# A change to a kernel

A Trainium2 kernel in Tile. Each change is traced through the code before it is run; then its result is given, and at the end why.

## The inputs

From the reference program:

~~~python
D_MODEL = 1024
BATCH = 1
SEQ = 512
DEPTH = 2
HEAD_DIM = 64
GRID_W = 64
ROPE_THETA = 10000.0
NORM_EPS = 1e-6
NEG_INF = -1e30
A_Q_HEADS = 8
A_KV_HEADS = 2
A_RADIUS = 128
B_PAIRS = ((128, 1), (512, 4), (2048, 16))
B_HEADS_PER_GROUP = 2
B_HEADS = B_HEADS_PER_GROUP * len(B_PAIRS)
C_HEADS = 4
C_QK_DIM = 32
C_V_DIM = 2 * C_QK_DIM
C_Q_BLOCK = 128
D_HEADS = 4
NA_ROWS = 8
NA_COLS = 16
D_MLP = 4 * D_MODEL
N_BRANCHES = 4
A_Q_COLS = A_Q_HEADS * HEAD_DIM
A_KV_COLS = A_KV_HEADS * HEAD_DIM
B_COLS = B_HEADS * HEAD_DIM
C_QK_COLS = C_HEADS * 2 * C_QK_DIM
C_V_COLS = C_HEADS * C_V_DIM
D_COLS = D_HEADS * HEAD_DIM
GATE_COLS = N_BRANCHES * D_MODEL
IN_SPLITS = (A_Q_COLS, A_KV_COLS, A_KV_COLS, B_COLS, B_COLS, B_COLS,
             C_QK_COLS, C_QK_COLS, C_V_COLS, D_COLS, D_COLS, D_COLS, GATE_COLS)
IN_COLS = sum(IN_SPLITS)
A_OUT = A_Q_HEADS * HEAD_DIM
B_OUT = B_HEADS_PER_GROUP * HEAD_DIM
C_OUT = C_HEADS * C_V_DIM
D_OUT = D_HEADS * HEAD_DIM
def setup_inputs(seed: int = 0) -> dict:
    key = jax.random.key(seed)
    ks = jax.random.split(key, 19)
    f32 = jnp.float32
    nrm = lambda kk, shape, sc: jax.random.normal(kk, shape, f32) * sc
    gain = lambda kk, shape: 1.0 + 0.02 * jax.random.normal(kk, shape, f32)
    return {
        "x": nrm(ks[0], (BATCH, SEQ, D_MODEL), 1.0),
        "attn_norm_g": gain(ks[1], (DEPTH, D_MODEL)),
        "w_in": nrm(ks[2], (DEPTH, D_MODEL, IN_COLS), D_MODEL ** -0.5),
        "a_qk_norm_g": gain(ks[3], (DEPTH, 2, HEAD_DIM)),
        "a_sink": nrm(ks[4], (DEPTH, A_Q_HEADS), 0.5),
        "b_qk_norm_g": gain(ks[5], (DEPTH, 2, HEAD_DIM)),
        "c_qk_norm_g": gain(ks[6], (DEPTH, 2, C_QK_DIM)),
        "c_lambda": nrm(ks[7], (DEPTH, 4, C_QK_DIM), 0.1),
        "c_subln_g": gain(ks[8], (DEPTH, C_V_DIM)),
        "d_qk_norm_g": gain(ks[9], (DEPTH, 2, HEAD_DIM)),
        "d_rel_bias": nrm(ks[10], (DEPTH, D_HEADS, 2 * NA_ROWS - 1, 2 * NA_COLS - 1), 0.1),
        "w_branch_a": nrm(ks[11], (DEPTH, A_OUT, D_MODEL), A_OUT ** -0.5),
        "w_branch_b": nrm(ks[12], (DEPTH, B_OUT, D_MODEL), B_OUT ** -0.5),
        "w_branch_c": nrm(ks[13], (DEPTH, C_OUT, D_MODEL), C_OUT ** -0.5),
        "w_branch_d": nrm(ks[14], (DEPTH, D_OUT, D_MODEL), D_OUT ** -0.5),
        "w_out": nrm(ks[15], (DEPTH, D_MODEL, D_MODEL), D_MODEL ** -0.5),
        "mlp_norm_g": gain(ks[16], (DEPTH, D_MODEL)),
        "w_up": nrm(ks[17], (DEPTH, D_MODEL, D_MLP), D_MODEL ** -0.5),
        "w_down": nrm(ks[18], (DEPTH, D_MLP, D_MODEL), D_MLP ** -0.5),
    }
def setup_inputs(seed=0):
    import zlib
    import numpy as np
    out = dict(_drawn_inputs(seed))
    spreads = {}
    factors = {'attn_norm_g': 2.954,
     'a_qk_norm_g': 8.0,
     'a_sink': 8.0,
     'b_qk_norm_g': 8.0,
     'c_qk_norm_g': 4.511,
     'c_subln_g': 5.106,
     'd_qk_norm_g': 8.0,
     'd_rel_bias': 6.527}
    for name, (base, spread) in spreads.items():
        noise = np.random.default_rng([zlib.crc32(name.encode()), seed]).standard_normal(out[name].shape)
        drawn = base * np.exp(spread * noise) if base else spread * noise
        out[name] = __import__('jax').numpy.asarray(drawn.astype(out[name].dtype))
    for name, factor in factors.items():
        out[name] = (out[name] * factor).astype(out[name].dtype)
    return out
~~~

## The kernel

This version passes the check below. Parts that the changes do not touch are left out, as marked.

~~~python
import math
from contextlib import ExitStack
import numpy as np
import concourse.bass as bass
import concourse.tile as tile
from concourse import mybir
from concourse.masks import make_identity
F32 = mybir.dt.float32
F32R = mybir.dt.float32r
I32 = mybir.dt.int32
AF = mybir.ActivationFunctionType
ALU = mybir.AluOpType
AX = mybir.AxisListType
PSUM = bass.MemoryType.PSUM
DRAM = bass.MemoryType.DRAM
P = 128
S = 512
NT = S // P
D = 1024
KD = D // P
DEPTH = 2
MLP = 4096
EPS = 1e-6
BIG = 1e30
TOP = 3.0e38
RSQRT_MAGIC = float(0x5F3759DF)
A_Q, A_K, A_V = 0, 512, 640
B_Q, B_K, B_V = 768, 1152, 1536
C_Q, C_K, C_V = 1920, 2176, 2432
D_Q, D_K, D_V = 2688, 2944, 3200
GATES = 3456
class Weights:
    def __init__(self):
        self.units = []
        self.size = 0
    def add(self, layer, name, k0, kk, segs):
        n = sum(w for _, w in segs)
        off = self.size
        self.units.append((off, layer, name, k0, kk, tuple(segs), n))
        self.size += P * kk * n
        return off, n
    def pack(self, mats):
        flat = np.empty(self.size, np.float32)
        for off, layer, name, k0, kk, segs, n in self.units:
            rows = mats[name][layer][k0 * P:(k0 + kk) * P].reshape(kk, P, -1)
            dst = flat[off:off + P * kk * n].reshape(P, kk, n)
            c = 0
            for s, w in segs:
                dst[:, :, c:c + w] = rows[:, :, s:s + w].transpose(1, 0, 2)
                c += w
        return flat
TOTAL_W = DEPTH * (D * 7552 + (512 + 128 + 256 + 256) * D + D * D + 2 * D * MLP)
NSTACK, NV, NPROB, NPT, NYS = 6, 3, 9, 5, 13
NQK = 4
CHAIN = 9.0
NPOOL = 5
NQS = 2
EVAC = 'act'
NLO, NHI, NRAW = 4, 4, 3
NLEFT, NRIGHT, NSPLIT = 3, 6, 2
BACKLOG = 1.0
STREAM = "D0 gD1 D1 A0 A1 gD2 zD2 gD0 zD0 zD1 B0 B1 B2 gA0 zA0 gA2 C0 zA2 gA1 zA1 C1 gB1 zB1 gC1 gB2 gB0 zB0 zB2 gC0 zC1 zC0 gC2 zC2"
class Job:
    def __init__(self, left):
        self.left = left
class Pair:
    def __init__(self, scored, done):
        self.turn, self.left, self.scored, self.done = 0, 2, scored, done
class Plan:
    def __init__(self):
        self.t = {"pe": 0.0, "dve": 0.0, "act": 0.0, "pool": 0.0}
        self.tasks = []
        self.free = {}
    def use(self, engine, us):
        self.t[engine] = max(self.t[engine], self.t["pe"]) + us
    def take(self, what, n=1):
        self.free[what] -= n
        assert self.free[what] >= 0, what
    def give(self, what, n=1):
        self.free[what] += n
    def has(self, what, n=1):
        return lambda: self.free[what] >= n
    def add(self, priority, gen):
        self.tasks.append([priority, len(self.tasks), gen, 0.0])
        self.tasks.sort(key=lambda x: (x[0], x[1]))
    def run(self):
        while self.tasks:
            best, wake = None, None
            for x in self.tasks:
                if callable(x[3]):
                    if x[3]():
                        best = x
                        break
                elif x[3] <= self.t["pe"]:
                    best = x
                    break
                else:
                    wake = x[3] if wake is None else min(wake, x[3])
            if best is None:
                assert wake is not None, "the plan cannot go on"
                self.t["pe"] = wake
                continue
            try:
                got = next(best[2])
            except StopIteration:
                self.tasks.remove(best)
                continue
            if callable(got):
                best[3] = got
            else:
                late = max(0.0, max(self.t["dve"], self.t["act"]) - self.t["pe"])
                best[3] = self.t["pe"] + BACKLOG * late + got if got else 0.0
def size(ap):
    n = 1
    for d in ap.shape[1:]:
        n *= d
    return n
def lambda_init(layer):
    return 0.8 - 0.6 * math.exp(-0.3 * layer)
class Net:
    def __init__(self, ctx, tc, ins, out, depth=DEPTH):
# ... lines 122 to 126 left out
        pool = lambda name, bufs, **kw: ctx.enter_context(tc.tile_pool(name=name, bufs=bufs, **kw))
        self.const = pool("const", 1)
        self.hp = pool("hp", 1)
        self.wp = pool("wp", 1)
        self.mm = pool("mm", 3, space=PSUM)
# ... lines 132 to 134 left out
    def setup(self):
        nc, c, I = self.nc, self.const, self.ins
        self.ident = c.tile([P, P], F32, name="ident")
        make_identity(nc, self.ident)
        self.ident_r = c.tile([P, P], F32R, name="ident_r")
        nc.vector.tensor_copy(self.ident_r, self.ident)
        self.rope64n = c.tile([P, 2, NT, 32], F32, name="rope64n")
        self.rope32n = c.tile([P, 2, NT, 16], F32, name="rope32n")
        nc.sync.dma_start(self.rope64n, I["rope64n"])
        nc.sync.dma_start(self.rope32n, I["rope32n"])
        self.blk = c.tile([P, 2], F32, name="blk")
# ... lines 146 to 148 left out
    def balanced_copy(self, out, in_):
        self.turn ^= 1
        if self.turn:
            self.nc.scalar.copy(out, in_)
        else:
            self.nc.vector.tensor_copy(out, in_)
    def act(self, n):
        self.plan.use("act", 0.06 + n / 1230)
    def dve(self, n, fast=False):
        self.plan.use("dve", 0.07 + n / (1920 if fast else 960))
    def pe(self, n):
        self.plan.t["pe"] += n / 2400
    def split(self, hi, lo, src):
        self.nc.scalar.copy(hi, src)
        self.nc.vector.tensor_tensor(lo, src, hi.bitcast(F32), op=ALU.subtract)
        self.act(size(src))
        self.dve(size(src))
    def transpose(self, out, in_):
        short = in_.dtype == F32R
        self.nc.tensor.transpose(out, in_, self.ident_r if short else self.ident)
        self.pe(128 if short else 256)
    def rsqrt(self, pool, ss, n, scale, tag, eng=None):
        nc = self.nc
        eng = eng or nc.gpsimd
        y = pool.tile([P, n], F32, name=f"rs_y_{tag}", tag=f"rs_y_{tag}")
        v = pool.tile([P, n], F32, name=f"rs_v_{tag}", tag=f"rs_v_{tag}")
        w = pool.tile([P, n], F32, name=f"rs_w_{tag}", tag=f"rs_w_{tag}")
        nc.vector.tensor_scalar(v, ss, scale, EPS, op0=ALU.mult, op1=ALU.add)
        nc.vector.tensor_scalar(y.bitcast(I32), v.bitcast(I32), -0.5, RSQRT_MAGIC, op0=ALU.mult, op1=ALU.add)
        for _ in range(3):
# ... lines 179 to 183 left out
    def unit(self, layer, name, k0, kk, segs):
        nc = self.nc
        off, n = self.W.add(layer, name, k0, kk, segs)
        raw = self.wp.tile([P, kk, n], F32, name="w_raw", tag="w_raw", bufs=NRAW)
        hi = self.wp.tile([P, kk, n], F32R, name="w_hi", tag="w_hi", bufs=NHI)
        lo = self.wp.tile([P, kk, n], F32R, name="w_lo", tag="w_lo", bufs=NLO)
# ... lines 190 to 195 left out
        return hi, lo
    def chunk(self, layer, name, k0, kt, segs, order=None):
        n = sum(w for _, w in segs)
        kk = max(1, min(kt, 768 // n))
        while kt % kk:
            kk -= 1
        got = []
        starts = range(0, kt, kk)
        if order:
            starts = sorted(starts, key=lambda k: max(order.index(k + j) for j in range(kk)))
        for k in starts:
            hi, lo = self.unit(layer, name, k0 + k, kk, segs)
            got += [(k + j, hi[:, j, :], lo[:, j, :]) for j in range(kk)]
        return got
    @staticmethod
    def col_chunks(start, total):
        c, left = start, total
        while left:
            w = 384 if left >= 384 else left
            yield c, w
            c += w
            left -= w
    def mm3(self, ps, st, mv, first, last):
        nc = self.nc
        nc.tensor.matmul(ps, st[0], mv[0], start=first, stop=False)
        nc.tensor.matmul(ps, st[0], mv[1], start=False, stop=False)
        nc.tensor.matmul(ps, st[1], mv[0], start=False, stop=last)
        self.pe(3 * size(mv[0]))
    def tm_steps(self, ps, act, toks, units):
        for i, (k, hi, lo) in enumerate(units):
            self.mm3(ps, (act[0][:, k, toks], act[1][:, k, toks]), (hi, lo), i == 0, i == len(units) - 1)
            if i % 2:
                yield 0
    def fm_steps(self, ps, act, units, c0, toks=slice(0, S)):
        for i, (k, hi, lo) in enumerate(units):
            self.mm3(ps, (hi[:, c0:c0 + P], lo[:, c0:c0 + P]), (act[0][:, k, toks], act[1][:, k, toks]),
                     i == 0, i == len(units) - 1)
            if i % 2:
                yield 0
    def tm_group(self, *args):
        for _ in self.tm_steps(*args):
            pass
    def fm_group(self, *args):
        for _ in self.fm_steps(*args):
            pass
    def squares(self, pool, x, ms):
        junk = pool.tile([P, x.shape[1]], F32, name="norm_sq", tag="norm_sq", bufs=1)
        self.nc.scalar.activation(junk, x, AF.Square, scale=D ** -0.5, accum_out=ms)
    def load_gain(self, pool, gain):
        g = pool.tile([P, D], F32, name="norm_g", tag="norm_g", bufs=1)
        self.nc.sync.dma_start(g, gain.partition_broadcast(P))
        return g
    def norm(self, pool, X, ms, g):
        nc = self.nc
        hi = self.hp.tile([P, KD, S], F32R, name="h_hi", tag="h_hi")
        lo = self.hp.tile([P, KD, S], F32R, name="h_lo", tag="h_lo")
        stt = nc.vector.scalar_tensor_tensor
        for t in range(NT):
            small = lambda name: pool.tile([P, 1], F32, name=name, tag=name, bufs=4)
            v, vh, y, w = small("norm_v"), small("norm_vh"), small("norm_y"), small("norm_w")
            nc.vector.tensor_scalar(v, ms[t][0], EPS, None, op0=ALU.add)
            for part in ms[t][1:]:
                nc.vector.tensor_tensor(v, v, part, op=ALU.add)
            nc.vector.tensor_scalar(y.bitcast(I32), v.bitcast(I32), -0.5, RSQRT_MAGIC, op0=ALU.mult, op1=ALU.add)
            nc.vector.tensor_scalar_mul(vh, v, -0.5)
            for _ in range(3):
                stt(w, y, y, vh, op0=ALU.mult, op1=ALU.mult)
                stt(y, w, 1.5, y, op0=ALU.add, op1=ALU.mult)
            for half in range(2):
                cs = slice(half * S, half * S + S)
                h = pool.tile([P, S], F32, name="norm_h", tag="norm_h", bufs=4)
                stt(h, X[t][:, cs], y, g[:, cs], op0=ALU.mult, op1=ALU.mult)
                ps = self.sps.tile([P, 4, P], F32, name="tp", tag="s")
                for j in range(4):
                    self.transpose(ps[:, j, :], h[:, j * P:(j + 1) * P])
                self.split(hi[:, half * 4:half * 4 + 4, t * P:(t + 1) * P],
                           lo[:, half * 4:half * 4 + 4, t * P:(t + 1) * P], ps)
        return hi, lo
    def load_gains(self, pool, layer):
        nc, I = self.nc, self.ins
        self.gain = {}
        for m, dh in (("a", 64), ("b", 64), ("c", 32), ("d", 64)):
            t = pool.tile([P, 2, dh], F32, name=f"gain_{m}", bufs=1)
# ... lines 279 to 281 left out
        self.sink = pool.tile([P, 8], F32, name="sink", bufs=1)
        nc.sync.dma_start(self.sink, I["a_sink"][layer].partition_broadcast(P))
        self.nsink = pool.tile([P, 8], F32, name="nsink", bufs=1)
        nc.vector.tensor_scalar_mul(self.nsink, self.sink, -1.0)
        lam = pool.tile([P, 4, 32], F32, name="lam", bufs=1)
        nc.sync.dma_start(lam.rearrange("p a d -> p (a d)"),
                          I["c_lambda"][layer].rearrange("a d -> (a d)").partition_broadcast(P))
        pr = pool.tile([P, 2, 32], F32, name="lam_pr", bufs=1)
        nc.vector.tensor_tensor(pr, lam[:, 0:4:2, :], lam[:, 1:4:2, :], op=ALU.mult)
        sm = pool.tile([P, 2], F32, name="lam_sm", bufs=1)
        nc.vector.tensor_reduce(sm, pr, axis=AX.X, op=ALU.add)
        ex = pool.tile([P, 2], F32, name="lam_ex", bufs=1)
        nc.scalar.activation(ex, sm, AF.Exp)
        self.nlam = pool.tile([P, 1], F32, name="nlam", bufs=1)
        nc.vector.tensor_tensor(self.nlam, ex[:, 1:2], ex[:, 0:1], op=ALU.subtract)
        nc.vector.tensor_scalar(self.nlam, self.nlam, -lambda_init(layer), None, op0=ALU.add)
        self.subln = pool.tile([P, 1], F32, name="subln", bufs=1)
        for half in range(2):
# ... lines 300 to 302 left out
    def rope_tables(self, pool, m, cs):
# ... lines 304 to 306 left out
        cg = pool.tile([P, NT, 2, dh], F32, name="cg", tag="cg", bufs=1)
        sg = pool.tile([P, NT, 2, dh], F32, name="sg", tag="sg", bufs=1)
# ... lines 309 to 319 left out
    def flat_gain(self, pool):
        g = self.gain["d"]
        t = pool.tile([P, 2, 64], F32, name="dgain", bufs=1)
        self.nc.vector.tensor_scalar_mul(t[:, 0, :], g[:, 0, :], -(64 ** -0.5))
        self.nc.vector.tensor_copy(t[:, 1, :], g[:, 1, :])
        return t
    def qk_norm(self, pool, ps, t, nq, nk, dh, rope=None, flat=None):
        nc = self.nc
        nh = nq + nk
        n = nh * dh
        hf = dh // 2
        qn = pool.tile([P, nh, dh], F32, name="qk_n", tag="qk_n", bufs=NQK)
        nc.scalar.copy(qn, ps[:, 0:n].rearrange("p (h d) -> p h d", d=dh))
        sq = pool.tile([P, nh, dh], F32, name="qk_sq", tag="qk_sq", bufs=2)
# ... lines 334 to 336 left out
        ss = pool.tile([P, nh], F32, name="qk_ss", tag="qk_ss", bufs=2)
# ... lines 338 to 357 left out
    def halves(self, pool, o, nq, nk, dh):
# ... lines 359 to 361 left out
        if dh == 64:
            b = pool.tile([P, nq + 2 * nk, 2 * dh], F32R, name="qk_s", tag="qk_s", bufs=NQS)
# ... lines 364 to 370 left out
        else:
            b = pool.tile([P, nq + nk, 3 * dh], F32R, name="qk_s", tag="qk_s", bufs=NQS)
# ... lines 373 to 376 left out
        for hi, one, lo, src_hi, src_lo in todo:
# ... lines 378 to 382 left out
    def project(self, pool, layer, job, order, segs, nq, nk, dh, rope=None, flat=None, plain=False, vcols=True):
        nc, plan = self.nc, self.plan
        nh = nq + nk
# ... lines 386 to 395 left out
        job.slots = count
# ... lines 397 to 401 left out
        units = self.chunk(layer, "in", 0, KD, segs)
        stacks = [pool.tile([P, 2, S], F32 if plain else F32R, name="stack", tag="stack", bufs=NSTACK) for _ in range(count)]
        at = {x: stacks[i // 2][0:rows, i % 2, :] for i, x in enumerate(blocks)}
# ... lines 405 to 413 left out
        if vcols:
            vt = pool.tile([P, NT, 4, 64], F32 if plain else F32R, name="v", tag="v", bufs=NV)
# ... lines 416 to 419 left out
        for t in range(NT):
            toks = slice(t * P, (t + 1) * P)
            tm_width = width if order != "col" else n
            ps = self.mm.tile([P, S], F32, name="mm", tag="mm")
# ... lines 424 to 436 left out
        if vcols and order == "col":
            ps = self.mm.tile([P, S], F32, name="mm", tag="mm")
# ... lines 439 to 442 left out
    def turn_heads(self, job, stacks, os, t, blocks, rows, order):
        yield CHAIN
        for s, st in enumerate(stacks):
            tp = self.sps.tile([P, 2, 2, P], os[0].dtype, name="tp", tag="s")
# ... lines 447 to 466 left out
    def evacuate(self, out, in_):
        if EVAC == "act" or EVAC == "bal" and self.plan.t["act"] <= self.plan.t["dve"]:
            self.nc.scalar.copy(out, in_)
            self.act(size(in_))
        else:
            self.nc.vector.tensor_copy(out, in_)
            self.dve(size(in_))
    def turn_values(self, pool, job, ps, vt):
        v_t = pool.tile([P, S], F32, name="v_t", tag="pt", bufs=NPT)
        self.nc.scalar.copy(v_t.rearrange("p (b g e) -> p g b e", b=4, e=4), ps.rearrange("p (g b e) -> p g b e", b=4, e=4))
        yield 0.5
        tp = self.sps.tile([P, NT, P], F32, name="tp", tag="s")
        for t in range(NT):
            self.transpose(tp[:, t, :], v_t[:, t * P:(t + 1) * P])
        for v in range(2):
            src = tp.rearrange("p t (h d) -> p t h d", d=64)[:, :, v, :]
            self.split(vt[:, :, 3 * v, :], vt[:, :, 1 + v, :], src)
        job.left -= 1
        yield 0
    def drop_heads(self, job, n=None):
        n = job.slots if n is None else n
        self.plan.give("stack", n)
        job.slots -= n
    def drop_values(self, job):
        self.plan.give("v", job.vslots)
    def scores(self, ps, q, ks, qc, kc):
        for i, k in enumerate(ks):
            self.nc.tensor.matmul(ps, q[:, qc], k[:, kc], start=i == 0, stop=i == len(ks) - 1)
            self.pe(size(ps))
    def values(self, pool, yp, prob_of, blocks, vt, half, first, last):
        nc = self.nc
        mm = nc.tensor.matmul
        queue = []
        def turn(kb, qbs):
            n = len(qbs) * P
            tp = self.sps.tile([P, S], F32, name="tp", tag="s")
            for i, qb in enumerate(qbs):
                self.transpose(tp[:, i * P:(i + 1) * P], prob_of(qb, kb))
            hi = pool.tile([P, S], F32R, name="pt_hi", tag="pt", bufs=NPT)
            lo = pool.tile([P, S], F32R, name="pt_lo", tag="pt", bufs=NPT)
            self.split(hi[:, 0:n], lo[:, 0:n], tp[:, 0:n])
            queue.append((kb, qbs[0] * P, n, hi, lo))
        def product(start, end):
            kb, q0, n, hi, lo = queue.pop(0)
            v = vt[:, kb, 2 * half:2 * half + 2, :].rearrange("p a d -> p (a d)")
            o = yp[:, q0:q0 + n]
            mm(o, v, hi[:, 0:n], start=start, stop=False, skip_group_check=True)
            mm(o, v, lo[:, 0:n], start=False, stop=end, skip_group_check=True)
            self.pe(2 * n)
# ... lines 516 to 521 left out
    def y_tiles(self, pool):
        return (pool.tile([P, S], F32R, name="y_hi", tag="ys", bufs=NYS),
                pool.tile([P, S], F32R, name="y_lo", tag="ys", bufs=NYS))
    def gather(self, pool, yp, y, half):
        here, there = (slice(64 * h, 64 * h + 64) for h in (half, 1 - half))
        rest = pool.tile([P, S], F32, name="y_rest", tag="prob2", bufs=1)
        self.nc.scalar.copy(rest[here, :], yp[there, :])
        self.nc.vector.tensor_tensor(y[here, :], yp[here, :], rest[here, :], op=ALU.add)
        self.act(S)
        self.dve(S)
    def may_store(self, m):
        return lambda: self.plan.free["ys"] >= 2
    def store(self, pool, m, src, back=lambda x: x):
        self.plan.take("ys", 2)
        self.need_y[m] -= 2
        y = self.y_tiles(pool)
        self.split(back(y[0]), back(y[1]), src)
        self.ys[m].append(y)
    def local_head(self, pool, m, pair, jobs, q, k, vt, mask_of, sink, half, back=None):
# ... lines 541 to 545 left out
        negm = pool.tile([P, NT], F32, name="negm", tag="negm", bufs=3)
        den = pool.tile([P, NT], F32, name="den", tag="den", bufs=3)
        probs = []
        for b in range(NT):
            k0, k1 = max(0, b - 1), min(NT, b + 2)
            n = (k1 - k0) * P
            sp = self.sps.tile([P, S], F32, name="s", tag="s")
            self.scores(sp[:, 0:n], q, k, slice(b * P, (b + 1) * P), slice(k0 * P, k1 * P))
            pr = pool.tile([P, S], F32, name="prob", tag="prob", bufs=NPROB)
# ... lines 555 to 567 left out
        if sink is not None:
            es = pool.tile([P, NT], F32, name="es", tag="es", bufs=2)
            nc.scalar.activation(es, negm, AF.Exp, bias=self.sink[:, sink:sink + 1])
            nc.vector.tensor_tensor(den, den, es, op=ALU.add)
        rd = pool.tile([P, NT], F32, name="rden", tag="rden", bufs=3)
        nc.vector.reciprocal(rd, den)
        for b, (pr, k0, n) in enumerate(probs):
# ... lines 575 to 579 left out
        yp = self.yps.tile([P, S], F32, name="y", tag="y")
        if half == 0:
            pair.turn += 0.5
        at = lambda qb, kb: probs[qb][0][:, (kb - probs[qb][1]) * P:(kb - probs[qb][1] + 1) * P]
# ... lines 584 to 586 left out
        if half == 0:
            yield plan.has("prob")
            plan.take("prob")
            pair.y = pool.tile([P, S], F32, name="y_sum", tag="prob", bufs=NPROB)
# ... lines 591 to 601 left out
    def mixer_a(self, pool, layer):
        nc, plan = self.nc, self.plan
        memo = {}
        def rope():
            if "r" not in memo:
                memo["r"] = self.rope_tables(pool, "a", self.rope64n)
            return memo["r"]
        order = [0, 4, 1, 5, 2, 6, 3, 7]
        jobs = [Job(2 + 1), Job(2 + 1)]
        chunks = [
            self.project(pool, layer, jobs[0], "nat", [(A_Q + 64 * h, 64) for h in order[:2]] + [(A_K, 128), (A_V, 128)],
                         2, 2, 64, rope),
            self.project(pool, layer, jobs[1], "nat", [(A_Q + 64 * h, 64) for h in order[2:]], 6, 0, 64, rope, vcols=False),
        ]
        def mask_of():
            if "m" not in memo:
                memo["m"] = pool.tile([P, 384], F32, name="mask_a", tag="mask", bufs=1)
                nc.sync.dma_start(memo["m"], self.ins["mask_a"])
            mask = memo["m"]
            return lambda b, k0: mask[:, (k0 - b + 1) * P:(min(NT, b + 2) - b + 1) * P]
        for p in range(4):
            def scored(p=p):
                self.drop_heads(jobs[1 if p else 0], 1)
                if p == 3:
                    self.drop_heads(jobs[0])
# ... lines 627 to 631 left out
    def mixer_d(self, pool, layer):
        nc, plan, I = self.nc, self.plan, self.ins
        flat = self.flat_gain(pool)
        jobs = [Job(2 + 1), Job(2 + 1)]
        chunks = []
        for p in range(2):
# ... lines 638 to 640 left out
            def mask_of(half, p=p, pair=pair):
                if half == 0:
                    pair.full = pool.tile([P, 2, 896], F32, name="d_full", tag="mask", bufs=1)
                    for h in range(2):
                        nc.sync.dma_start(pair.full[:, h, :], I["mask_d"])
                        plan.take("prob")
                        bias = pool.tile([P, 384], F32, name="d_bias", tag="prob", bufs=NPROB)
# ... lines 648 to 662 left out
        def rope():
            if "r" not in memo:
                memo["r"] = self.rope_tables(pool, "b", self.rope64n)
            return memo["r"]
        jobs = [Job(2 + 1) for _ in range(3)]
        chunks = []
# ... lines 669 to 673 left out
    def dilated(self, pool, jobs):
        nc, plan = self.nc, self.plan
        yield lambda: all(j.left == 0 for j in jobs) and plan.free["prob"] >= 6
        mask = pool.tile([P, 896 + 256], F32, name="mask_b", tag="mask", bufs=1)
# ... lines 678 to 680 left out
        for i in range(2):
# ... lines 682 to 684 left out
            den = pool.tile([P, NT, 2], F32, name="den2", tag="den2", bufs=2)
            dsum = pool.tile([P, NT], F32, name="den", tag="den", bufs=3)
            rd = pool.tile([P, NT], F32, name="rden", tag="rden", bufs=3)
            wide = []
            thin = [pool.tile([P, 2, 2 * P], F32, name="prob_n", tag="prob", bufs=NPROB) for _ in range(2)]
            for c in range(NT):
                cs = slice(c * P, (c + 1) * P)
                sp = self.sps.tile([P, S], F32, name="s", tag="s")
# ... lines 693 to 697 left out
                sq = self.sps.tile([P, S], F32, name="s", tag="s")
# ... lines 699 to 702 left out
                m0 = pool.tile([P, 2], F32, name="negm2", tag="negm2", bufs=4)
                pw = pool.tile([P, S], F32, name="prob", tag="prob", bufs=NPROB)
# ... lines 705 to 727 left out
            yp = self.yps.tile([P, S], F32, name="y", tag="y")
# ... lines 729 to 731 left out
            for g in (1, 2):
                tp = self.sps.tile([P, S], F32, name="tp", tag="s")
                for c in range(NT):
                    self.transpose(tp[:, c * P:(c + 1) * P], thin[c // 2][:, c % 2, (g - 1) * P:g * P])
                pt = pool.tile([P, S], F32, name="pt_p", tag="pt", bufs=NPT)
# ... lines 737 to 748 left out
            if i == 0:
                plan.take("prob")
                y = pool.tile([P, S], F32, name="y_sum", tag="prob", bufs=NPROB)
# ... lines 752 to 762 left out
        def rope():
            if "r" not in memo:
                memo["r"] = self.rope_tables(pool, "c", self.rope32n)
            return memo["r"]
        jobs = [Job(2 + 1) for _ in range(2)]
        chunks = []
# ... lines 769 to 775 left out
    def differential(self, pool, job, pair, i):
# ... lines 777 to 780 left out
        for b in range(NT):
            negm = pool.tile([P, 2], F32, name="negm2", tag="negm2", bufs=4)
            den = pool.tile([P, 2], F32, name="denc", tag="denc", bufs=3)
            sps = [self.sps.tile([P, S], F32, name="s", tag="s") for _ in range(2)]
# ... lines 785 to 787 left out
            for c in range(2):
                nc.vector.tensor_reduce(negm[:, c:c + 1], sps[c], axis=AX.X, op=ALU.min)
                pr = pool.tile([P, S], F32, name="prob", tag="prob", bufs=NPROB) if c == 0 else \
                    pool.tile([P, S], F32, name="prob2", tag="prob2", bufs=1)
# ... lines 792 to 795 left out
            rd = pool.tile([P, 2], F32, name="rdenc", tag="rdenc", bufs=3)
# ... lines 797 to 811 left out
        yp = self.yps.tile([P, S], F32, name="y", tag="y")
# ... lines 813 to 817 left out
        if i == 0:
            plan.take("prob")
            pair.y = pool.tile([P, S], F32, name="y_sum", tag="prob", bufs=NPROB)
# ... lines 821 to 827 left out
        ysq = pool.tile([P, S], F32, name="c_y2", tag="prob2", bufs=1)
# ... lines 829 to 831 left out
        sp = self.sps.tile([P, S], F32, name="s", tag="s")
# ... lines 833 to 835 left out
        ms = pool.tile([P, 2 * NT], F32, name="c_ms", tag="c_ms", bufs=2)
        nc.vector.tensor_copy(ms, sp[:, 0:2 * NT])
        r = self.rsqrt(pool, ms, 2 * NT, 1.0 / 64, "c")
        rb = pool.tile([P, 2 * NT, 64], F32, name="c_rb", tag="prob2", bufs=1)
# ... lines 840 to 842 left out
        tp = self.sps.tile([P, NT, P], F32, name="tp", tag="s")
# ... lines 844 to 849 left out
    def gates(self, pool, layer, m, c0, w):
        nc, plan = self.nc, self.plan
        units = self.chunk(layer, "in", 0, KD, [(GATES + m * D + c0, w)])
        for f in range(0, w, P):
# ... lines 854 to 856 left out
            gp = self.mm.tile([P, S], F32, name="mm", tag="mm")
            yield from self.fm_steps(gp, self.hT, units, f)
            sg = pool.tile([P, S], F32, name="sig", tag="ys", bufs=NYS)
# ... lines 860 to 862 left out
    def branch(self, pool, layer, m, c0, w, merged, turn):
# ... lines 864 to 866 left out
        units = self.chunk(layer, f"branch_{'abcd'[m]}", 0, len(ys), [(c0, w)])
        for f in range(0, w, P):
            ft = (c0 + f) // P
            sg = self.sig[m][c0 + f]
            zp = self.mm.tile([P, S], F32, name="mm", tag="mm")
# ... lines 872 to 887 left out
    def attention(self, layer):
        nc, tc, I, plan = self.nc, self.tc, self.ins, self.plan
        with tc.tile_pool(name=f"attn{layer}", bufs=1) as pool:
            self.load_gains(pool, layer)
            merged = pool.tile([P, KD, S], F32, name="merged")
# ... lines 893 to 916 left out
            def all_of():
                for x in stream:
                    yield from x
            plan.add(5, all_of())
            plan.run()
            hi = self.hp.tile([P, KD, S], F32R, name="m_hi", tag="h_hi")
            lo = self.hp.tile([P, KD, S], F32R, name="m_lo", tag="h_lo")
            for f in self.merges:
                nc.scalar.activation(hi[:, f, :], merged[:, f, :], AF.Copy, scale=0.5)
                nc.vector.scalar_tensor_tensor(lo[:, f, :], merged[:, f, :], 0.5, hi[:, f, :].bitcast(F32),
                                               op0=ALU.mult, op1=ALU.subtract)
        return hi, lo
    def add_rows(self, pool, X, act, layer, name, k0, ms=None, order=None, out=None):
        nc = self.nc
        chunks = list(self.col_chunks(0, D)) if ms is None else [(0, 256), (256, 384), (640, 384)]
        for i, (c0, w) in enumerate(chunks):
            units = self.chunk(layer, name, k0, KD, [(c0, w)], order)
            for t in range(NT):
                ps = self.mm.tile([P, S], F32, name="mm", tag="mm")
                self.tm_group(ps[:, 0:w], act, slice(t * P, (t + 1) * P), units)
                x = X[t][:, c0:c0 + w]
                nc.vector.tensor_tensor(x, x, ps[:, 0:w], op=ALU.add)
                if out is not None:
                    nc.sync.dma_start(out[t * P:(t + 1) * P, c0:c0 + w], x)
                if ms is not None:
                    part = pool.tile([P, 1], F32, name=f"ms{i}", tag=f"ms{i}", bufs=4)
                    self.squares(pool, x, part)
                    ms[t].append(part)
    def up(self, pool, layer, j, u):
        nc = self.nc
        for c0, w in self.col_chunks(0, D):
            units = self.chunk(layer, "up", 0, KD, [(j * D + c0, w)])
            tiles = [self.mm.tile([P, S], F32, name="mm", tag="mm") for _ in range(w // P)] if j == 0 and c0 == 0 else None
            if tiles:
                for ts in (slice(0, S // 2), slice(S // 2, S)):
                    for f in range(w // P):
                        self.fm_group(tiles[f][:, ts], self.hT, units, f * P, ts)
            for f in range(0, w, P):
                ft = (c0 + f) // P
                if tiles:
                    ps = tiles[f // P]
                else:
                    ps = self.mm.tile([P, S], F32, name="mm", tag="mm")
                    self.fm_group(ps, self.hT, units, f)
                r = pool.tile([P, S], F32, name="relu", tag="relu", bufs=2)
                nc.scalar.activation(r, ps, AF.Relu)
                nc.scalar.activation(u[:, ft, :], r, AF.Square)
                yield
    def left_sums(self, pool, x, eng):
        h, kh = S // 2, KD // 2
        x11, x12, x21, x22 = x[:, 0:kh, 0:h], x[:, kh:, 0:h], x[:, 0:kh, h:], x[:, kh:, h:]
        def put(src):
            hi = pool.tile([P, kh, h], F32R, name="l_hi", tag="l_hi", bufs=NLEFT)
            lo = pool.tile([P, kh, h], F32R, name="l_lo", tag="l_lo", bufs=NLEFT)
            self.split(hi, lo, src)
            return hi, lo
        def total(a, b, op):
            s = pool.tile([P, kh, h], F32, name="l_sum", tag="l_sum", bufs=2)
            eng.tensor_tensor(s, a, b, op=op)
            return s
        yield put(x11)
        s1 = total(x21, x22, ALU.subtract)
        yield put(s1)
        s2 = total(s1, x11, ALU.subtract)
        yield put(s2)
        yield put(total(s2, x12, ALU.add))
        yield put(total(x11, x21, ALU.subtract))
        yield put(x12)
        yield put(x22)
    def right_sums(self, pool, layer, name, k0, eng):
        nc = self.nc
        kk, n = 2, D // 2
        def load(kh, nh):
            got = []
            for k in range(k0 + kh * 4, k0 + kh * 4 + 4, kk):
                off, _ = self.W.add(layer, name, k, kk, [(nh * n, n)])
                raw = pool.tile([P, kk, n], F32, name="r_raw", tag="r_raw", bufs=NRIGHT)
                nc.sync.dma_start(raw, self.ins["wflat"][off:off + P * kk * n].rearrange("(p k n) -> p k n", p=P, k=kk))
                got.append(raw)
            return got
        def put(raws):
            got = []
            for raw in raws:
                hi = pool.tile([P, kk, n], F32R, name="r_hi", tag="r_hi", bufs=NSPLIT)
                lo = pool.tile([P, kk, n], F32R, name="r_lo", tag="r_lo", bufs=NSPLIT)
                self.split(hi, lo, raw)
                got += [(hi[:, k, :], lo[:, k, :]) for k in range(kk)]
            return got
        def add(to, of):
            for a, b in zip(to, of):
                eng.tensor_tensor(a, a, b, op=ALU.add)
        w11 = load(0, 0)
        yield put(w11)
        w12 = load(0, 1)
        add(w11, w12)
        yield put(w11)
        w22 = load(1, 1)
        add(w11, w22)
        yield put(w11)
        yield put(w22)
        add(w12, w22)
        yield put(w12)
        w21 = load(1, 0)
        yield put(w21)
        add(w11, w21)
        yield put(w11)
    def add_product(self, pool, X, x, layer, name, k0, alone, ms=None, out=None):
        nc = self.nc
        n = D // 2
        bank = {}
        def onto(t, nh, ps, op, last=False):
            x = X[t][:, nh * n:nh * n + n]
            nc.vector.tensor_tensor(x, x, ps, op=op)
            if last and out is not None:
                nc.sync.dma_start(out[t * P:(t + 1) * P, nh * n:nh * n + n], x)
            if last and ms is not None:
                part = pool.tile([P, 1], F32, name=f"ms{len(ms[t])}", tag=f"ms{len(ms[t])}", bufs=4)
                self.squares(pool, x, part)
                ms[t].append(part)
        eng = nc.gpsimd if alone else nc.vector
        left, right = self.left_sums(pool, x, nc.vector), self.right_sums(pool, layer, name, k0, eng)
        for p, ((hi, lo), w) in enumerate(zip(left, right)):
            if p in (0, 1):
                bank[p] = [self.sps.tile([P, S], F32, name="u", tag="s") for _ in range(2)]
            ps = bank[p % 2] if p < 5 else [self.mm.tile([P, S], F32, name="mm", tag="mm") for _ in range(2)]
            fresh = p in (0, 1, 5, 6)
            for k, (whi, wlo) in enumerate(w):
                first, end = fresh and k == 0, k == len(w) - 1
                for q in range(2):
                    toks = slice(q * P, (q + 1) * P)
                    for i, (a, b) in enumerate(((hi, whi), (hi, wlo), (lo, whi))):
                        nc.tensor.matmul(ps[q], a[:, k, toks], b, start=first and i == 0, stop=end and i == 2,
                                         skip_group_check=True)
                        self.pe(n)
            for q in range(2):
                if p == 0:
                    onto(q, 0, ps[q], ALU.add)
                elif p == 1:
                    onto(2 + q, 1, ps[q], ALU.add)
                elif p == 2:
                    onto(q, 1, ps[q], ALU.subtract)
                elif p == 3:
                    onto(q, 1, ps[q], ALU.add, True)
                elif p == 4:
                    onto(2 + q, 0, ps[q], ALU.add)
                    onto(2 + q, 1, ps[q], ALU.subtract, True)
                elif p == 5:
                    onto(q, 0, ps[q], ALU.add, True)
                else:
                    onto(2 + q, 0, ps[q], ALU.add, True)
            yield
    def run(self):
        nc, tc, I = self.nc, self.tc, self.ins
        x_dram = [I["x"][t * P:(t + 1) * P, :] for t in range(NT)]
        with tc.tile_pool(name="first", bufs=1) as pool:
            X = [pool.tile([P, D], F32, name=f"x0_{t}") for t in range(NT)]
            nc.sync.dma_start(X[0], x_dram[0])
            g = self.load_gain(pool, I["attn_norm_g"][0])
            for t in range(1, NT):
                nc.sync.dma_start(X[t], x_dram[t])
            self.setup()
            ms = []
            for t in range(NT):
                ms.append([pool.tile([P, 1], F32, name="ms0", tag="ms0", bufs=4)])
                self.squares(pool, X[t], ms[t][0])
            self.hT = self.norm(pool, X, ms, g)
        for layer in range(self.depth):
            act = self.attention(layer)
            last = layer == self.depth - 1
            with tc.tile_pool(name=f"mlp{layer}", bufs=1) as pool:
                X = [pool.tile([P, D], F32, name=f"x_{t}") for t in range(NT)]
                for t in range(NT):
                    nc.sync.dma_start(X[t], x_dram[t])
                g = self.load_gain(pool, I["mlp_norm_g"][layer])
                ms = [[] for _ in range(NT)]
                self.add_rows(pool, X, act, layer, "out", 0, ms, self.merges)
                self.hT = self.norm(pool, X, ms, g)
                if not last:
                    g = self.load_gain(pool, I["attn_norm_g"][layer + 1])
                prev = None
                for j in range(4):
                    u = pool.tile([P, KD, S], F32, name="u", tag="u", bufs=2)
                    for _ in self.up(pool, layer, j, u):
                        if prev is not None:
                            next(prev, None)
                    end = j == 3
                    ms = [[] for _ in range(NT)] if end and not last else None
                    prev = self.add_product(pool, X, u, layer, "down", j * KD, end, ms, self.out if end and last else None)
                for _ in prev:
                    pass
                if not last:
                    xs = self.dram.tile([S, D], F32, name=f"x_save{layer}")
                    x_dram = [xs[t * P:(t + 1) * P, :] for t in range(NT)]
                    for t in range(NT):
                        nc.sync.dma_start(x_dram[t], X[t])
                    self.hT = self.norm(pool, X, ms, g)
PLACE = np.arange(S)
TOKEN = PLACE // P * P + 4 * (PLACE % 32) + PLACE % P // 32
GRID = np.stack([TOKEN[16 * (np.arange(P) // 4) + 4 * b + np.arange(P) % 4] for b in range(NT)])
GRID_ROW, GRID_COL = GRID // 64, GRID % 64
def constants():
    def rope(tokens, dim):
        inv = (np.float32(10000.0) ** (-np.arange(0, dim, 2, dtype=np.float32) / np.float32(dim))).astype(np.float32)
        ang = (tokens[..., None].astype(np.float32) * inv).astype(np.float32)
        return np.ascontiguousarray(np.stack([np.cos(ang), np.sin(ang)], axis=1).astype(np.float32))
# ... lines 1122 to 1128 left out
    parts = []
    for b, k0, n in ((1, 0, 3), (0, 0, 2), (3, 2, 2)):
# ... lines 1131 to 1136 left out
def relative(bias):
    n, h = bias.shape[:2]
    dr = GRID_ROW[0:3].reshape(1, -1) - GRID_ROW[1][:, None] + 7
    dc = GRID_COL[0:3].reshape(1, -1) - GRID_COL[1][:, None] + 15
    wide = np.concatenate([bias.reshape(n, h, -1), np.zeros((n, h, 1), bias.dtype)], axis=2)
    return np.ascontiguousarray(wide[:, :, np.where((dc >= 0) & (dc < 31), dr * 31 + dc, 15 * 31)])
SMALL = ["attn_norm_g", "a_qk_norm_g", "a_sink", "b_qk_norm_g", "c_qk_norm_g", "c_lambda", "c_subln_g",
         "d_qk_norm_g", "mlp_norm_g"]
def kernel(**inputs):
# ... lines 1146 to 1151 left out
    ins = {k: nc.dram_tensor(f"in_{k}", s, F32, kind="ExternalInput").ap() for k, s in shapes.items()}
    out = nc.dram_tensor("out_y", (S, D), F32, kind="ExternalOutput").ap()
# ... lines 1154 to 1164 left out
~~~

## The check

Each version is built for the chip and then run in the instruction-level simulator with its race detector on. The run must end, and the outputs must be finite and agree with the reference within bounds. A version can fail by a data race, a semaphore race, a deadlock, NaN or inf, wrong values, a read of memory that it has not written, or a refusal by the build. The simulator fills memory that was never written with NaN and refuses most reads of bytes that still belong to an earlier tile. Tile gives a tile its slot at its first write; tiles of one tag take their slots in the order in which the code first writes them, while other ready work may be reordered; a deadlock over slots is found when the kernel is built.

## Change 1, to the kernel above

~~~diff
--- before.py
+++ after.py
@@ -57,7 +57,7 @@
 NQS = 2
 EVAC = 'act'
 NLO, NHI, NRAW = 4, 4, 3
-NLEFT, NRIGHT, NSPLIT = 3, 6, 2
+NLEFT, NRIGHT, NSPLIT = 8, 6, 2
 BACKLOG = 1.0
 STREAM = "D0 gD1 D1 A0 A1 gD2 zD2 gD0 zD0 zD1 B0 B1 B2 gA0 zA0 gA2 C0 zA2 gA1 zA1 C1 gB1 zB1 gC1 gB2 gB0 zB0 zB2 gC0 zC1 zC0 gC2 zC2"
 class Job:
@@ -245,7 +245,7 @@
         g = pool.tile([P, D], F32, name="norm_g", tag="norm_g", bufs=1)
         self.nc.sync.dma_start(g, gain.partition_broadcast(P))
         return g
-    def norm(self, pool, X, ms, g):
+    def norm(self, pool, X, ms, g, tag="norm_h", bufs=2):
         nc = self.nc
         hi = self.hp.tile([P, KD, S], F32R, name="h_hi", tag="h_hi")
         lo = self.hp.tile([P, KD, S], F32R, name="h_lo", tag="h_lo")
@@ -261,9 +261,10 @@
             for _ in range(3):
                 stt(w, y, y, vh, op0=ALU.mult, op1=ALU.mult)
                 stt(y, w, 1.5, y, op0=ALU.add, op1=ALU.mult)
+            both = pool.tile([P, 2, S], F32, name=tag, tag=tag, bufs=bufs)
             for half in range(2):
                 cs = slice(half * S, half * S + S)
-                h = pool.tile([P, S], F32, name="norm_h", tag="norm_h", bufs=4)
+                h = both[:, half, :]
                 stt(h, X[t][:, cs], y, g[:, cs], op0=ALU.mult, op1=ALU.mult)
                 ps = self.sps.tile([P, 4, P], F32, name="tp", tag="s")
                 for j in range(4):
@@ -926,14 +927,14 @@
                 nc.vector.scalar_tensor_tensor(lo[:, f, :], merged[:, f, :], 0.5, hi[:, f, :].bitcast(F32),
                                                op0=ALU.mult, op1=ALU.subtract)
         return hi, lo
-    def add_rows(self, pool, X, act, layer, name, k0, ms=None, order=None, out=None):
+    def add_rows(self, pool, X, act, layer, name, k0, ms=None, order=None, out=None, chunks=((0, 256), (256, 384), (640, 384))):
         nc = self.nc
-        chunks = list(self.col_chunks(0, D)) if ms is None else [(0, 256), (256, 384), (640, 384)]
         for i, (c0, w) in enumerate(chunks):
             units = self.chunk(layer, name, k0, KD, [(c0, w)], order)
             for t in range(NT):
                 ps = self.mm.tile([P, S], F32, name="mm", tag="mm")
-                self.tm_group(ps[:, 0:w], act, slice(t * P, (t + 1) * P), units)
+                for k, (row, hi, lo) in enumerate(units):
+                    self.mm3(ps[:, 0:w], act(row, t), (hi, lo), k == 0, k == KD - 1)
                 x = X[t][:, c0:c0 + w]
                 nc.vector.tensor_tensor(x, x, ps[:, 0:w], op=ALU.add)
                 if out is not None:
@@ -962,16 +963,16 @@
                 nc.scalar.activation(r, ps, AF.Relu)
                 nc.scalar.activation(u[:, ft, :], r, AF.Square)
                 yield
+    def left_split(self, pool, src):
+        hi, lo = (pool.tile([P, KD // 2, S // 2], F32R, name=x, tag="left", bufs=NLEFT) for x in ("l_hi", "l_lo"))
+        self.split(hi, lo, src)
+        return hi, lo
     def left_sums(self, pool, x, eng):
         h, kh = S // 2, KD // 2
         x11, x12, x21, x22 = x[:, 0:kh, 0:h], x[:, kh:, 0:h], x[:, 0:kh, h:], x[:, kh:, h:]
-        def put(src):
-            hi = pool.tile([P, kh, h], F32R, name="l_hi", tag="l_hi", bufs=NLEFT)
-            lo = pool.tile([P, kh, h], F32R, name="l_lo", tag="l_lo", bufs=NLEFT)
-            self.split(hi, lo, src)
-            return hi, lo
+        put = lambda src: self.left_split(pool, src)
         def total(a, b, op):
-            s = pool.tile([P, kh, h], F32, name="l_sum", tag="l_sum", bufs=2)
+            s = pool.tile([P, kh, h], F32, name="l_sum", tag="left", bufs=NLEFT)
             eng.tensor_tensor(s, a, b, op=op)
             return s
         yield put(x11)
@@ -1020,21 +1021,14 @@
         yield put(w21)
         add(w11, w21)
         yield put(w11)
-    def add_product(self, pool, X, x, layer, name, k0, alone, ms=None, out=None):
+    def add_product(self, pool, X, x, layer, name, k0):
         nc = self.nc
         n = D // 2
         bank = {}
-        def onto(t, nh, ps, op, last=False):
+        def onto(t, nh, ps, op):
             x = X[t][:, nh * n:nh * n + n]
             nc.vector.tensor_tensor(x, x, ps, op=op)
-            if last and out is not None:
-                nc.sync.dma_start(out[t * P:(t + 1) * P, nh * n:nh * n + n], x)
-            if last and ms is not None:
-                part = pool.tile([P, 1], F32, name=f"ms{len(ms[t])}", tag=f"ms{len(ms[t])}", bufs=4)
-                self.squares(pool, x, part)
-                ms[t].append(part)
-        eng = nc.gpsimd if alone else nc.vector
-        left, right = self.left_sums(pool, x, nc.vector), self.right_sums(pool, layer, name, k0, eng)
+        left, right = self.left_sums(pool, x, nc.vector), self.right_sums(pool, layer, name, k0, nc.vector)
         for p, ((hi, lo), w) in enumerate(zip(left, right)):
             if p in (0, 1):
                 bank[p] = [self.sps.tile([P, S], F32, name="u", tag="s") for _ in range(2)]
@@ -1056,14 +1050,14 @@
                 elif p == 2:
                     onto(q, 1, ps[q], ALU.subtract)
                 elif p == 3:
-                    onto(q, 1, ps[q], ALU.add, True)
+                    onto(q, 1, ps[q], ALU.add)
                 elif p == 4:
                     onto(2 + q, 0, ps[q], ALU.add)
-                    onto(2 + q, 1, ps[q], ALU.subtract, True)
+                    onto(2 + q, 1, ps[q], ALU.subtract)
                 elif p == 5:
-                    onto(q, 0, ps[q], ALU.add, True)
+                    onto(q, 0, ps[q], ALU.add)
                 else:
-                    onto(2 + q, 0, ps[q], ALU.add, True)
+                    onto(2 + q, 0, ps[q], ALU.add)
             yield
     def run(self):
         nc, tc, I = self.nc, self.tc, self.ins
@@ -1089,27 +1083,32 @@
                     nc.sync.dma_start(X[t], x_dram[t])
                 g = self.load_gain(pool, I["mlp_norm_g"][layer])
                 ms = [[] for _ in range(NT)]
-                self.add_rows(pool, X, act, layer, "out", 0, ms, self.merges)
-                self.hT = self.norm(pool, X, ms, g)
+                mine = lambda k, t: tuple(x[:, k, t * P:(t + 1) * P] for x in act)
+                self.add_rows(pool, X, mine, layer, "out", 0, ms, self.merges)
+                self.hT = self.norm(pool, X, ms, g, "r_raw", NRIGHT)
                 if not last:
                     g = self.load_gain(pool, I["attn_norm_g"][layer + 1])
                 prev = None
                 for j in range(4):
                     u = pool.tile([P, KD, S], F32, name="u", tag="u", bufs=2)
-                    for _ in self.up(pool, layer, j, u):
-                        if prev is not None:
+                    for i, _ in enumerate(self.up(pool, layer, j, u)):
+                        if prev is not None and (j < 3 or i):
                             next(prev, None)
-                    end = j == 3
-                    ms = [[] for _ in range(NT)] if end and not last else None
-                    prev = self.add_product(pool, X, u, layer, "down", j * KD, end, ms, self.out if end and last else None)
-                for _ in prev:
-                    pass
+                    if j < 3:
+                        prev = self.add_product(pool, X, u, layer, "down", j * KD)
+                parts = {}
+                for kh in range(2):
+                    for th in range(2):
+                        parts[kh, th] = self.left_split(pool, u[:, 4 * kh:4 * kh + 4, th * (S // 2):(th + 1) * (S // 2)])
+                act = lambda k, t: tuple(x[:, k % 4, t % 2 * P:t % 2 * P + P] for x in parts[k // 4, t // 2])
+                ms = [[] for _ in range(NT)] if not last else None
+                self.add_rows(pool, X, act, layer, "down", 3 * KD, ms, None, self.out if last else None)
                 if not last:
                     xs = self.dram.tile([S, D], F32, name=f"x_save{layer}")
                     x_dram = [xs[t * P:(t + 1) * P, :] for t in range(NT)]
                     for t in range(NT):
                         nc.sync.dma_start(x_dram[t], X[t])
-                    self.hT = self.norm(pool, X, ms, g)
+                    self.hT = self.norm(pool, X, ms, g, "r_raw", NRIGHT)
 PLACE = np.arange(S)
 TOKEN = PLACE // P * P + 4 * (PLACE % 32) + PLACE % P // 32
 GRID = np.stack([TOKEN[16 * (np.arange(P) // 4) + 4 * b + np.arange(P) % 4] for b in range(NT)])
~~~

### Trace

1. The hunks in order.
- `NLEFT` goes from 3 to 8.
- `norm` gains `tag` and `bufs`. It replaces two `[P, S]` tiles per `t` with one `[P, 2, S]` tile.
- `add_rows` takes `chunks` as a default and calls `act(row, t)` as a function, with `mm3` inline.
- `left_split` is new. `l_hi`, `l_lo` and `l_sum` share tag `left`.
- `add_product` loses `alone`, `ms` and `out`.
- `run` performs the fourth down block with `add_rows`, starts the j=3 interleave at i=1, and puts `norm`'s tiles on tag `r_raw`.

2. Space. One `[P, 4, 256]` tile is 4096 bytes per partition. Before, 3 + 3 + 2 = 8 such slots existed; now `left` has 8, so nothing grows. In the mlp pool the four 2048-byte `norm_h` slots disappear, because `r_raw` is already `[P, 2, 512]` × 6. In pool `first`, 2 × 4096 bytes replaces 4 × 2048. The total does not rise.

3. Can the shared `left` tag deadlock? First writes within one product, numbered:
- 1, 2: x11 hi and lo
- 3: s1; 4, 5: its split
- 6: s2; 7, 8: its split
- 9: s2+x12; 10, 11: its split
- 12: x11-x21; 13, 14: its split
- 15, 16: x12
- 17, 18: x22

Tile 9 needs one free slot. Tiles 1 and 2 were last read by product 0's matmuls, written earlier in the code. Tile 14, if it takes the place of 6, waits for 6's last reader, the addition producing 9. Tile 17 can take 9's slot, last read by the split producing 10 and 11. In program order at most a sum, the previous sum and one split pair are live, about four of eight. Every wait points backwards, and F32 and F32R already share a tag in `ys`.

4. Does product 2 finish before its left tiles and its `u` are needed elsewhere? `up` yields 3 + 3 + 2 = 8 times (chunks 384, 384, 256). For j=1 and j=2, eight `next` calls run the seven products and then exhaust the generator. For j=3, `if prev is not None and (j < 3 or i)` skips i=0 and leaves i=1..7, seven calls. `zip(left, right)` has seven pairs, and each call runs one product including its `onto`, up to `yield`. The seventh call runs p=6, after which only the loop end remains. So removing `for _ in prev: pass` drops no work.

5. The `u` tag has two slots. The tile of j=3 takes the place of j=1's, whose readers were all emitted during j=2's `up`. Product 2 reads j=2's tile in the other slot. Backward waits only.

6. The last block. The four `left_split` calls hold eight `left` tiles to the end of `add_rows`, exactly eight slots. Do any others remain live? All of product 2's matmuls and sums precede these calls (step 4), and `add_rows` allocates nothing on `left`. So eight slots come free without waiting on anything later. Sources are `u[:, 4*kh:4*kh+4, th*256:(th+1)*256]`, shape `[P, 4, 256]`; `up` has written ft 0..7 over all 512 columns by then.

7. Indices in `act(k, t)`. k=0, t=0 gives `parts[0, 0]`, row 0, columns 0:128. k=5, t=1 gives `parts[1, 0]`, row 1, columns 128:256, i.e. u row 5, tokens 128:256. k=7, t=3 gives `parts[1, 1]`, row 3, columns 128:256, i.e. row 7, tokens 384:512. `chunk` returns `k + j` without `k0`, so rows run 0..7 while the weights start at block `3 * KD` = 24 and end at 31 of 32. Both agree.

8. Late binding: `mine` closes over `act`, later rebound to a lambda. `mine` is called only in the earlier `add_rows`, while `act` still holds the attention pair; the lambda assigned afterwards reads `parts`, not `act`. With `self.merges` as order, `row` carries the unit's own row, so start and stop follow the enumeration index and the operand follows `row`, as `tm_steps` did.

9. The matmuls. The stationary operand is `[P, 128]`, the moving one `[P, w]` with w of 256 or 384, and the output fits one bank. One group per `mm` tile starts at k=0 and stops at k=7. TensorE reads SBUF and writes PSUM; VectorE then adds with one PSUM input, which the Trainium skill's PSUM page allows.

10. Weights. With n=256, `kk` drops from 3 to 2; with n=384 it is 2. Each chunk needs four hi and four lo units, matching `NHI` and `NLO`. Blocks 24..31 cover 1024×1024 once, like the four 512×512 loads they replace, so the packed total keeps its size. The body of `unit` is partly left out; its visible call to `W.add` passes name and rows through.

11. Is `r_raw` safe for `norm`? `norm` writes four tiles there and transposes them. Each `right_sums` loads w11, w12, w22 and then w21, two tiles each. w21 needs two slots while w11 lives to the end; w22's last reader, `add(w12, w22)` and the earlier puts, precedes that load. The first norm's tiles end before it in code order, and the second norm starts after product 2. Six slots suffice. Both halves of `both` are written by `stt` before their transposes read them.

12. Statistics and output. `ms0..ms2` are used twice in the non-last layer, four slots each. The first norm reads the first set before the second set is made. Parts cover 256 + 384 + 384 = 1024 columns. In the last layer `ms=None`, and `out` gets each column range once after its final addition; products 0..2 added to `X` earlier, and Tile orders those accesses to the same tile. The saved `X` DMAs also follow `add_rows`.

13. Values. The first three blocks keep their seven-product signs unchanged. The fourth is a direct three-term product, no less accurate than the one it replaces.

14. Weighing: no unclosed place was found. The riskiest new access is the eight simultaneous `left` tiles in eight slots, closed by the seven `next` calls at i=1..7 that emit all of product 2 beforehand. The forecast is a pass, with small doubt from the left-out lines.

Verdict before the run: it passes the check (chance of passing: 91 in 100).

### Result

The version passed the check. It also gave the right result on a Trainium2 chip.

## Why change 1 passed

A near version deadlocked:

~~~text
DeadlockException: Deadlock detected!
Tile w_hi_9262 (needed by I-9265, InstTensorCopy from kernel.py::162) is waiting for a slot of tag 'w_hi' (without tag= or offset=, a tile's tag is its name) of pool 'wp' (bufs=4); all of that tag's slots are held by w_hi_9238, w_hi_9244, w_hi_9250, w_hi_9256.
Tile w_raw_9279 (needed by I-9282, InstDMACopy from kernel.py::190) is waiting for a slot of tag 'w_raw' (without tag= or offset=, a tile's tag is its name) of pool 'wp' (bufs=3); all of that tag's slots are held by w_raw_9261, w_raw_9267, w_raw_9273.
[cut]
~~~

From that version to this one (the hunks that bear on the fault; 4 others are left out):

~~~diff
--- before.py
+++ after.py
@@ -1095,10 +1097,11 @@
                     if j < 3:
                         prev = self.add_product(pool, X, u, layer, "down", j * KD)
-                hi = self.hp.tile([P, KD, S], F32R, name="u_hi", tag="h_hi")
-                lo = self.hp.tile([P, KD, S], F32R, name="u_lo", tag="h_lo")
-                for k in range(KD):
-                    self.split(hi[:, k, :], lo[:, k, :], u[:, k, :])
+                parts = {}
+                for kh in range(2):
+                    for th in range(2):
+                        parts[kh, th] = self.left_split(pool, u[:, 4 * kh:4 * kh + 4, th * (S // 2):(th + 1) * (S // 2)])
+                act = lambda k, t: tuple(x[:, k % 4, t % 2 * P:t % 2 * P + P] for x in parts[k // 4, t // 2])
                 ms = [[] for _ in range(NT)] if not last else None
-                self.add_rows(pool, X, (hi, lo), layer, "down", 3 * KD, ms, None, self.out if last else None, ((0, S), (S, S)))
+                self.add_rows(pool, X, act, layer, "down", 3 * KD, ms, None, self.out if last else None)
                 if not last:
                     xs = self.dram.tile([S, D], F32, name=f"x_save{layer}")
~~~

The place most easily broken is the last down block's call to `add_rows`. `chunk` emits every unit of a column chunk before the first matmul, and the loop over `t` in `range(NT)` reads all of them again for each of four token tiles. So a chunk may hold no more than `NHI` = 4 and `NLO` = 4 units. The line that keeps this is the default `chunks=((0, 256), (256, 384), (640, 384))`, left in force by the new call. In `kk = max(1, min(kt, 768 // n))`, width 256 gives 3, lowered to 2 because 8 is not divisible by 3. Width 384 gives 2. Both give 8 / 2 = 4 units.

The near version passed `((0, S), (S, S))`. With `n` = 512, `kk` is 1, so a chunk has eight units. The message agrees: `w_hi_9262` waits while `w_hi_9238`, `w_hi_9244`, `w_hi_9250` and `w_hi_9256` hold all four slots. Their last readers come only after the remaining units are written. `w_raw_9279` is stuck behind it, since `w_raw_9261`, `w_raw_9267` and `w_raw_9273` are not yet split.

The rule comes from the code's slot counts and the message: a tile cannot wait for a slot whose last reader can run only after work that needs that tile. Here the last readers are the matmuls of token tile 3; they need a fourth `mm` tile out of three slots, and the first of those is freed only when token tile 0 has used all eight units.

The trace in hindsight. Step 10 decided it: four hi and four lo units per chunk, "matching `NHI` and `NLO`". It did not add that all must stay live through four values of `t`, which makes four the limit. Step 14 put the greatest risk on the eight `left` tiles in eight slots; the near run broke on `w_hi` instead. Recounted and confirmed: 3 + 3 + 2 = 8 `left` slots, eight yields of `up`, seven products, weight blocks 24 to 31. Step 10 leaned on the partly omitted body of `unit`. The pass settles the doubts over shared `left` and `r_raw`; the correct result on the chip was reported separately.

To carry over. When a call changes the column widths given to `chunk`, recompute `kk` and compare the units per chunk with `NHI` and `NLO`, because all of them stay live until the last token tile has read them.
